# A change to a kernel

A Trainium2 kernel in Tile. Each change is traced through the code before it is run; then its result is given, and at the end why.

## The reference

~~~python
import numpy as np
def setup_inputs():
    N, E, D = 512, 65536, 1024
    return {
        "features": np.random.randn(N, D).astype(np.float32),
        "src": np.random.randint(0, N, size=(E,)).astype(np.int64),
        "dst": np.random.randint(0, N, size=(E,)).astype(np.int64),
        "w": np.random.randn(D, D).astype(np.float32),
    }
def reference(features, src, dst, w):
    N, D = features.shape
    src_feat = features[src]
    msg = src_feat @ w
    out = np.zeros((N, D), dtype=np.float32)
    np.add.at(out, dst, msg)
    return out.astype(np.float32)
import numpy as _np_drawn
_drawn = setup_inputs
def setup_inputs():
    _np_drawn.random.seed(125018694)
    return _drawn()
~~~

## The kernel

This version passes the check below.

~~~python
from contextlib import ExitStack
import concourse.bass as bass
import concourse.tile as tile
from concourse import bass_utils, mybir
from concourse._compat import with_exitstack
FP = mybir.dt.float32
FPH = mybir.dt.float16
BF = mybir.dt.bfloat16
I32 = mybir.dt.int32
U32 = mybir.dt.uint32
I16 = mybir.dt.int16
U8 = mybir.dt.uint8
F8 = mybir.dt.float8e5
ALU = mybir.AluOpType
ACTF = mybir.ActivationFunctionType
P = 128
N_NODES = 512
D = 1024
E = 65536
NCOLS = E // P
XCOLS = NCOLS + 2
CHUNKS = [64, 64, 112, 112, 104, 58]
FIRST = 2
CMAX = max(CHUNKS)
LANES = 8
WORD_BITS = (0x1F3 << 9) | 0x1DF
@with_exitstack
def kernel_body(
    ctx: ExitStack,
    tc: tile.TileContext,
    features: bass.AP,
    src: bass.AP,
    dst: bass.AP,
    w: bass.AP,
    out: bass.AP,
):
    nc = tc.nc
    N, Dm = features.shape
    E_ = src.shape[0]
    assert (N, Dm, E_) == (N_NODES, D, E), (N, Dm, E_)
    NS = N // P
    ND = Dm // P
    assert sum(CHUNKS) == XCOLS
    sb = ctx.enter_context(tc.tile_pool(name="mp_sb", bufs=1))
    psum = ctx.enter_context(tc.tile_pool(name="mp_psum", bufs=7, space=bass.MemoryType.PSUM))
    psum1 = ctx.enter_context(tc.tile_pool(name="mp_psum1", bufs=1, space=bass.MemoryType.PSUM))
    ring_ctx = tc.tile_pool(name="mp_ring", bufs=2)
    ring = ring_ctx.__enter__()
    ctx.enter_context(tc.manual_schedule())
    vec, act, pe, pool = nc.vector, nc.scalar, nc.tensor, nc.gpsimd
    src_raw = sb.tile([P, XCOLS, 2], I32, name="src_raw")
    dst_raw = sb.tile([P, XCOLS, 2], I32, name="dst_raw")
    src_v = src.rearrange("(p j) -> p j", p=P).bitcast(I32).rearrange("p (j t) -> p j t", t=2)
    dst_v = dst.rearrange("(p j) -> p j", p=P).bitcast(I32).rearrange("p (j t) -> p j t", t=2)
    starts = [sum(CHUNKS[:t]) for t in range(len(CHUNKS))]
    ca = starts[FIRST]
    nc.sync.dma_start(src_raw[:, 0:ca, :], src_v[:, 0:ca, :])
    nc.sync.dma_start(dst_raw[:, 0:ca, :], dst_v[:, 0:ca, :])
    ident = sb.tile([P, P], FPH, name="ident")
    pool.memset(ident[:], 1.0)
    pool.affine_select(ident[:], ident[:], pattern=[[-1, P]], compare_op=ALU.is_equal,
                       fill=0.0, base=0, channel_multiplier=1)
    f_sb = sb.tile([P, NS, D], FPH, name="f_sb")
    f_v = features.rearrange("(a i j) d -> i a j d", a=32, i=NS, j=4)
    for i in range(NS):
        pool.dma_start(f_sb[:, i, :], f_v[i])
    w_sb = sb.tile([P, ND, D], FPH, name="w_sb")
    w_v = w.rearrange("(m p) d -> p m d", p=P)
    pool.dma_start(w_sb[:, 0:4, 0:512], w_v[:, 0:4, 0:512])
    pool.dma_start(src_raw[:, ca:NCOLS, :], src_v[:, ca:, :])
    pool.dma_start(dst_raw[:, ca:NCOLS, :], dst_v[:, ca:, :])
    pool.dma_start(w_sb[:, 4:8, 0:512], w_v[:, 4:8, 0:512])
    pool.dma_start(w_sb[:, :, 512:D], w_v[:, :, 512:D])
    ones = sb.tile([P, ca], I32, name="ones")
    vec.memset(ones[:], 1)
    vec.memset(src_raw[:, NCOLS:XCOLS, :], -1)
    vec.memset(dst_raw[:, NCOLS:XCOLS, :], 0)
    u_t = sb.tile([P, XCOLS], I32, name="u_t")
    sh_t = sb.tile([P, XCOLS], I32, name="sh_t")
    e_t = sb.tile([P, XCOLS], I32, name="e_t")
    v_t = sb.tile([P, XCOLS], I32, name="v_t")
    vs_t = sb.tile([P, XCOLS], I32, name="vs_t")
    vd_t = sb.tile([P, ca], I32, name="vd_t")
    wi_t = sb.tile([P, XCOLS], I32, name="wi_t")
    dl_t = sb.tile([P, ca], I32, name="dl_t")
    kx_t = sb.tile([P, XCOLS, 4], I32, name="kx_t")
    lx_t = sb.tile([P, ca, 4], I32, name="lx_t")
    dk_t = sb.tile([P, XCOLS], I32, name="dk_t")
    z_t = sb.tile([P, CMAX, 4], I32, name="z_t")
    far_t = sb.tile([P, CMAX, LANES], FP, name="far_t")
    top = sb.tile([P, 1], FP, name="top")
    vec.memset(top[:], 158.0 * 8388608.0)
    bits_t = sb.tile([P, CMAX, LANES], I32, name="bits_t")
    pack_t = sb.tile([P, NCOLS], I32, name="pack_t")
    pair_t = sb.tile([P, NCOLS // 2], I32, name="pair_t")
    m_t = sb.tile([P, NCOLS // 2], I32, name="m_t")
    def codes(a, b):
        s, d = src_raw[:, a:b, 0], dst_raw[:, a:b, 0]
        vec.tensor_scalar(u_t[:, a:b], d, 1, 16, op0=ALU.logical_shift_right, op1=ALU.bitwise_and)
        vec.scalar_tensor_tensor(u_t[:, a:b], s, 12, u_t[:, a:b],
                                 op0=ALU.bitwise_and, op1=ALU.bitwise_or)
        act.activation(v_t[:, a:b], u_t[:, a:b], ACTF.Copy, bias=36.0, scale=3.0)
        vec.tensor_scalar(sh_t[:, a:b], s, 3, 3, op0=ALU.bitwise_and, op1=ALU.logical_shift_left)
        vec.tensor_scalar(e_t[:, a:b], d, 31 if b <= ca else 0x1DF, None, op0=ALU.bitwise_and)
    def values(a, b):
        if b <= ca:
            vec.tensor_tensor(vd_t[:, a:b], ones[:, a:b], e_t[:, a:b],
                              op=ALU.logical_shift_left)
        vec.tensor_tensor(vs_t[:, a:b], v_t[:, a:b], sh_t[:, a:b], op=ALU.logical_shift_left)
    def find_pairs(a, b):
        vec.scalar_tensor_tensor(pack_t[:, a:b], src_raw[:, a:b, 0], 9, dst_raw[:, a:b, 0],
                                 op0=ALU.logical_shift_left, op1=ALU.bitwise_or)
        act.activation(m_t[:, a // 2:b // 2], pack_t[:, a + 1:b:2], ACTF.Copy, bias=262144.0)
        pr = pair_t[:, a // 2:b // 2]
        vec.tensor_tensor(pr, pack_t[:, a:b:2], pack_t[:, a + 1:b:2], op=ALU.bitwise_xor)
        vec.tensor_scalar(pr, pr, WORD_BITS, None, op0=ALU.bitwise_and)
    def part_pairs(a, b):
        odd = vs_t[:, a + 1:b:2]
        vec.scalar_tensor_tensor(odd, pair_t[:, a // 2:b // 2], 0, odd,
                                 op0=ALU.not_equal, op1=ALU.mult)
    def take_out():
        mf = sb.tile([P, 1], FP, name="mf")
        mi = sb.tile([P, 1], I32, name="mi")
        vec.scalar_tensor_tensor(m_t[:], pair_t[:], 0, m_t[:], op0=ALU.is_equal, op1=ALU.mult,
                                 accum_out=mf[:])
        vec.tensor_copy(mi[:], mf[:])
        vec.tensor_scalar(src_raw[:, NCOLS:NCOLS + 1, 0], mi[:], 9, 512,
                          op0=ALU.logical_shift_right, op1=ALU.bitwise_xor)
        vec.tensor_scalar(dst_raw[:, NCOLS:NCOLS + 1, 0], mi[:], 511, None,
                          op0=ALU.bitwise_and)
    def lanes(to, key, x, k):
        act.activation(key, x, ACTF.Copy, bias=-(0.5 - 0.5 ** (k + 1)), scale=0.5 ** k)
        for l in range(0, LANES, 2):
            act.activation(to[:, :, l // 2], key, ACTF.Copy,
                           bias=-float(l + 65536 * (l + 1)), scale=65537.0)
    def s_lanes(a, b):
        lanes(kx_t[:, a:b], wi_t[:, a:b], src_raw[:, a:b, 0], 4)
    def d_lanes(a, b):
        lanes(lx_t[:, a:b], dl_t[:, a:b], dst_raw[:, a:b, 0], 6)
    def d_words(a, b):
        n = b - a
        act.activation(dk_t[:, a:b], e_t[:, a:b], ACTF.Copy, bias=-240.0)
        for l in range(0, LANES, 2):
            act.activation(z_t[:, :n, l // 2], dk_t[:, a:b], ACTF.Copy, scale=-65537.0,
                           bias=(64.0 * l + 31 - 240) * 65537 + 65536 * 65)
        act.activation(far_t[:, :n], z_t[:, :n].bitcast(I16), ACTF.Abs)
        act.activation(bits_t[:, :n], far_t[:, :n], ACTF.Relu, scale=-8388608.0, bias=top[:])
        xo = ring.tile([P, CMAX, LANES], I32, name="xo", tag="xo")
        act.activation(xo[:, :n].bitcast(U32), bits_t[:, :n].bitcast(FP), ACTF.Copy)
        return xo
    cpack_ps = psum1.tile([P, 256], FP, name="cpack_ps", padded_shape=[P, 512])
    def onehots(a, n, xo=None):
        b = a + n
        so = ring.tile([P, CMAX, 32], I32, name="so", tag="so")
        do = ring.tile([P, CMAX, 64], I32, name="do", tag="do")
        if xo is None:
            xo = ring.tile([P, CMAX, LANES], I32, name="xo", tag="xo")
            vec.scalar_tensor_tensor(
                xo[:, :n, :], lx_t[:, a:b].bitcast(I16), 0,
                vd_t[:, a:b].unsqueeze(2).broadcast_to([P, n, LANES]),
                op0=ALU.is_equal, op1=ALU.mult)
        kx = kx_t[:, a:b].bitcast(I16)
        vsb = vs_t[:, a:b].unsqueeze(2).broadcast_to([P, n, LANES])
        for p in range(32 // LANES):
            vec.scalar_tensor_tensor(
                so[:, :n, p * LANES:(p + 1) * LANES], kx, p * LANES, vsb,
                op0=ALU.is_equal, op1=ALU.mult)
        for k in range(8):
            o = do[:, :n, k * LANES:(k + 1) * LANES]
            if k <= 6:
                vec.tensor_scalar(o, xo[:, :n, :], 6 - k, 0x40404040,
                                  op0=ALU.logical_shift_left, op1=ALU.bitwise_and)
            else:
                vec.tensor_scalar(o, xo[:, :n, :], 1, 0x40404040,
                                  op0=ALU.logical_shift_right, op1=ALU.bitwise_and)
        return so, do
    def count(a, n, so, do):
        for c in range(0, n, 2):
            pe.matmul(
                cpack_ps[:],
                so[:, c:c + 2, :].bitcast(F8),
                do[:, c:c + 2, :].bitcast(F8),
                start=(a + c == 0),
                stop=(a + c == XCOLS - 2),
                perf_mode=mybir.MatmulPerfMode.DoubleRow,
                skip_group_check=True,
            )
    def idle(n):
        idle_ps = psum.tile([P, P], FP, name="idle_ps", tag="ps", padded_shape=[P, 512])
        for _ in range(n):
            pe.matmul(idle_ps[:], ident[:], ident[:], start=True, stop=True)
    ft_sb = sb.tile([P, ND, NS, P], FPH, name="ft_sb")
    fw_sb = sb.tile([P, NS, D], FPH, name="fw_sb")
    def transposes():
        for m2 in range(0, ND, 2):
            t_ps = psum.tile([P, 2, NS, P], FPH, name="t_ps", tag="ps")
            for m in range(2):
                for i in range(NS):
                    pe.transpose(t_ps[:, m, i, :], f_sb[:, i, (m2 + m) * P:(m2 + m + 1) * P],
                                 ident[:])
            act.copy(ft_sb[:, m2:m2 + 2], t_ps[:])
    def project(h, groups):
        ps = [psum.tile([P, 512], FP, name="p_ps", tag="ps") for _ in groups]
        for m in range(ND):
            for i, p_ps in zip(groups, ps):
                pe.matmul(p_ps[:], ft_sb[:, m, i, :], w_sb[:, m, h * 512:(h + 1) * 512],
                          start=(m == 0), stop=(m == ND - 1))
        for i, p_ps in zip(groups, ps):
            act.copy(fw_sb[:, i, h * 512:(h + 1) * 512], p_ps[:])
    c0 = CHUNKS[0]
    idle(72)
    codes(0, ca)
    s_lanes(0, c0)
    d_lanes(0, c0)
    find_pairs(0, ca)
    values(0, ca)
    part_pairs(0, ca)
    s_lanes(c0, ca)
    d_lanes(c0, ca)
    transposes()
    so, do = onehots(0, c0)
    count(0, c0, so, do)
    so, do = onehots(c0, ca - c0)
    spans = [(a, a + n) for a, n in zip(starts, CHUNKS)]
    s_lanes(*spans[2])
    find_pairs(ca, NCOLS)
    take_out()
    codes(ca, XCOLS)
    xos = {2: d_words(*spans[2])}
    s_lanes(*spans[3])
    values(ca, XCOLS)
    part_pairs(ca, NCOLS)
    project(0, range(NS))
    xos[3] = d_words(*spans[3])
    count(c0, ca - c0, so, do)
    for i in range(NS):
        if i == 2:
            s_lanes(*spans[4])
        project(1, [i])
    s_lanes(*spans[5])
    for t in range(FIRST, len(CHUNKS)):
        so, do = onehots(starts[t], CHUNKS[t], xos[t])
        if t + 2 < len(CHUNKS):
            xos[t + 2] = d_words(*spans[t + 2])
        count(starts[t], CHUNKS[t], so, do)
    idle(32)
    ring_ctx.__exit__(None, None, None)
    late = ctx.enter_context(tc.tile_pool(name="mp_late", bufs=1))
    cp_i = late.tile([P, 2, P], I32, name="cp_i")
    fld = late.tile([P, 4, NS, P], I32, name="fld")
    ct_sb = late.tile([P, 4, NS, P], FPH, name="ct_sb")
    accs = late.tile([P, 8], FP, name="accs")
    cp_v = cpack_ps.rearrange("p (b h lj) -> p h b lj", b=8, h=2)
    quarters = [(0, 0), (1, 0), (0, 1), (1, 1)]
    for q, (jd, lh) in enumerate(quarters):
        if jd == 0:
            vec.tensor_scalar(cp_i[:, lh].rearrange("p (b lj) -> p b lj", b=8), cp_v[:, lh],
                              32.0, None, op0=ALU.mult)
        for i in range(NS):
            vec.tensor_scalar(fld[:, q, i, :].rearrange("p (lj b) -> p lj b", b=8),
                              cp_i[:, lh].rearrange("p (b lj) -> p lj b", b=8),
                              3 * (i + 4 * jd), 7,
                              op0=ALU.logical_shift_right, op1=ALU.bitwise_and)
        act.activation(ct_sb[:, q], fld[:, q], ACTF.Copy, accum_out=accs[:, q:q + 1])
    mx_i = late.tile([P, 1], I32, name="mx_i")
    s1 = late.tile([P, 1], FP, name="s1")
    one_f = late.tile([P, 1], FP, name="one_f")
    lost = late.tile([1, 1], I32, name="lost")
    vec.memset(one_f[:], 1.0)
    vec.tensor_reduce(mx_i[:], cp_i[:], axis=mybir.AxisListType.XY, op=ALU.max)
    vec.tensor_scalar(accs[:, 4:5], mx_i[:], float(1 << 24), -4194304.0,
                      op0=ALU.is_ge, op1=ALU.mult)
    out_v = out.rearrange("(h l j r) d -> h j l r d", h=2, l=4, j=2)
    for q, (jd, lh) in enumerate(quarters):
        out_sb = late.tile([P, D], FP, name=f"out_sb{q}")
        for h in range(2):
            o_ps = psum.tile([P, 512], FP, name="o_ps", tag="ps")
            for i in range(NS):
                pe.matmul(o_ps[:], ct_sb[:, q, i, :], fw_sb[:, i, h * 512:(h + 1) * 512],
                          start=(i == 0), stop=(i == NS - 1))
            o = out_sb[:, h * 512:(h + 1) * 512]
            if h == 0:
                act.copy(o, o_ps[:])
            else:
                vec.tensor_copy(o, o_ps[:])
            nc.sync.dma_start(out_v[lh, jd][:, :, h * 512:(h + 1) * 512], o)
        if q == 0:
            vec.tensor_reduce(s1[:], accs[:, 0:5], axis=mybir.AxisListType.X, op=ALU.add)
        if q == 1:
            sum_ps = psum.tile([1, 1], FP, name="sum_ps", tag="ps", padded_shape=[P, 512])
            pe.matmul(sum_ps[:], s1[:], one_f[:], start=True, stop=True)
            vec.tensor_scalar(lost[:], sum_ps[:], float(E), None, op0=ALU.not_equal)
    flag = nc.values_load(lost[0:1, 0:1], min_val=0, max_val=1)
    with tc.If(flag > 0):
        general_path(tc, psum, features, w, out, src_raw, dst_raw)
def general_path(tc, psum, features, w, out, src_raw, dst_raw):
    nc = tc.nc
    vec, pe = nc.vector, nc.tensor
    NS, ND = N_NODES // P, D // P
    with tc.tile_pool(name="gp_sb", bufs=1) as gp:
        f32 = gp.tile([P, NS, D], FP, name="gp_f")
        nc.gpsimd.dma_start(f32[:], features.rearrange("(i p) d -> p i d", p=P))
        w32 = gp.tile([P, ND, D], FP, name="gp_w")
        nc.gpsimd.dma_start(w32[:], w.rearrange("(m p) d -> p m d", p=P))
        iota = gp.tile([P, N_NODES], FP, name="gp_iota")
        row = gp.tile([P, 1], FP, name="gp_row")
        vec.memset(iota[:], 1.0)
        vec.memset(row[:], -1.0)
        vec.tensor_tensor_scan(iota[:], iota[:], iota[:], row[:], op0=ALU.mult, op1=ALU.add)
        ks = gp.tile([P, NCOLS], FP, name="gp_ks")
        kd = gp.tile([P, NCOLS], FP, name="gp_kd")
        vec.tensor_copy(ks[:], src_raw[:, 0:NCOLS, 0])
        vec.tensor_copy(kd[:], dst_raw[:, 0:NCOLS, 0])
        zero = gp.tile([P, N_NODES], BF, name="gp_zero")
        vec.memset(zero[:], 0.0)
        c_ps = [psum.tile([P, N_NODES], FP, name=f"gp_c{i}", tag="ps") for i in range(NS)]
        for i in range(NS):
            pe.matmul(c_ps[i][:], zero[:, 0:P], zero[:], start=True, stop=False,
                      skip_group_check=True)
        so = gp.tile([P, N_NODES], BF, name="gp_so")
        do = gp.tile([P, N_NODES], BF, name="gp_do")
        with tc.For_i(0, NCOLS, 1) as c:
            vec.tensor_scalar(so[:], iota[:], ks[:, bass.ds(c, 1)], None, op0=ALU.is_equal)
            vec.tensor_scalar(do[:], iota[:], kd[:, bass.ds(c, 1)], None, op0=ALU.is_equal)
            for i in range(NS):
                pe.matmul(c_ps[i][:], so[:, i * P:(i + 1) * P], do[:], start=False, stop=False,
                          skip_group_check=True)
        for i in range(NS):
            pe.matmul(c_ps[i][:], zero[:, 0:P], zero[:], start=False, stop=True,
                      skip_group_check=True)
        c32 = gp.tile([P, NS, N_NODES], FP, name="gp_c32")
        for i in range(NS):
            vec.tensor_copy(c32[:, i, :], c_ps[i][:])
        at32 = gp.tile([P, ND, N_NODES], FP, name="gp_at")
        for m in range(ND):
            a_ps = psum.tile([P, N_NODES], FP, name="gp_aps", tag="ps")
            for i in range(NS):
                pe.matmul(a_ps[:], f32[:, i, m * P:(m + 1) * P], c32[:, i, :],
                          start=(i == 0), stop=(i == NS - 1))
            vec.tensor_copy(at32[:, m, :], a_ps[:])
        for q in range(NS):
            for h in range(2):
                o_ps = psum.tile([P, 512], FP, name="gp_ops", tag="ps")
                for m in range(ND):
                    pe.matmul(o_ps[:], at32[:, m, q * P:(q + 1) * P],
                              w32[:, m, h * 512:(h + 1) * 512],
                              start=(m == 0), stop=(m == ND - 1))
                o_sb = gp.tile([P, 512], FP, name="gp_o", bufs=2)
                vec.tensor_copy(o_sb[:], o_ps[:])
                nc.gpsimd.dma_start(out[q * P:(q + 1) * P, h * 512:(h + 1) * 512], o_sb[:])
_INS = ['features', 'src', 'dst', 'w']
_OUTS = [((512, 1024), 'float32')]
def kernel(**inputs):
    import numpy as _np
    import concourse.bacc as _bacc
    import concourse.tile as _tile
    from concourse import mybir as _mybir
    from concourse.bass_utils import run_bass_kernel_spmd as _run
    nc = _bacc.Bacc("TRN2", target_bir_lowering=False, num_devices=1)
    arrays, args = {}, []
    for name in _INS:
        a = _np.ascontiguousarray(inputs[name])
        if a.dtype.kind in "iu":
            a = a.astype(_np.int64)
        arrays[f"in_{name}_dram"] = a
        args.append(nc.dram_tensor(f"in_{name}_dram", a.shape, _mybir.dt.from_np(a.dtype), kind="ExternalInput").ap())
    for i, (shape, dtype) in enumerate(_OUTS):
        dt = _mybir.dt.from_np(_np.dtype(dtype))
        args.append(nc.dram_tensor(f"out_{i}_dram", shape, dt, kind="ExternalOutput").ap())
    with _tile.TileContext(nc) as tc:
        kernel_body(tc, *args)
    r = _run(nc, [arrays], core_ids=[0])
    got = tuple(r.results[0][f"out_{i}_dram"] for i in range(len(_OUTS)))
    return got[0]
~~~

## The check

Each version is built for the chip and then run in the instruction-level simulator with its race detector on. The run must end, and the outputs must be finite and agree with the reference within bounds. A version can fail by a data race, a semaphore race, a deadlock, NaN or inf, wrong values, a read of memory that it has not written, or a refusal by the build. The simulator fills memory that was never written with NaN and refuses most reads of bytes that still belong to an earlier tile. Tile gives a tile its slot at its first write; tiles of one tag take their slots in the order in which the code first writes them, while other ready work may be reordered; a deadlock over slots is found when the kernel is built. The race detector takes semaphore waits and drains, with what follows from them, as order. Queue order serves between TensorE's matmuls and transposes, except in the row-tile case below; on another engine it does not order a compute instruction's write after an earlier compute instruction's read, whatever the distance. It also counts as data races, when nothing orders them, two engines on one PSUM bank and 32-partition quadrant, reads included; two matmuls from different row tiles of one tiling mode into one bank and quadrant; and two Pool instructions in which different Q7 cores both read or both write the same 16 partitions, the cores being counted from each operand's start partition. A wait on an engine's compute instruction covers its earlier compute instructions. Most reads of SBUF or PSUM bytes last written under another tensor's name are refused, padding included.

## Change 1, to the kernel above

~~~diff
--- before.py
+++ after.py
@@ -19,7 +19,7 @@
 E = 65536
 NCOLS = E // P
 XCOLS = NCOLS + 2
-CHUNKS = [64, 64, 112, 112, 104, 58]
+CHUNKS = [40, 64, 112, 104, 88, 66, 40]
 FIRST = 2
 CMAX = max(CHUNKS)
 LANES = 8
@@ -60,6 +60,14 @@
     pool.memset(ident[:], 1.0)
     pool.affine_select(ident[:], ident[:], pattern=[[-1, P]], compare_op=ALU.is_equal,
                        fill=0.0, base=0, channel_multiplier=1)
+    ones = sb.tile([P, ca], I32, name="ones")
+    top = sb.tile([P, 1], FP, name="top")
+    blank = sb.tile([P, 512], FPH, name="blank")
+    pool.memset(ones[:], 1)
+    pool.memset(top[:], 158.0 * 8388608.0)
+    pool.memset(src_raw[:, NCOLS:XCOLS, :], -1)
+    pool.memset(dst_raw[:, NCOLS:XCOLS, :], 0)
+    vec.memset(blank[:], 0.0)
     f_sb = sb.tile([P, NS, D], FPH, name="f_sb")
     f_v = features.rearrange("(a i j) d -> i a j d", a=32, i=NS, j=4)
     for i in range(NS):
@@ -71,10 +79,6 @@
     pool.dma_start(dst_raw[:, ca:NCOLS, :], dst_v[:, ca:, :])
     pool.dma_start(w_sb[:, 4:8, 0:512], w_v[:, 4:8, 0:512])
     pool.dma_start(w_sb[:, :, 512:D], w_v[:, :, 512:D])
-    ones = sb.tile([P, ca], I32, name="ones")
-    vec.memset(ones[:], 1)
-    vec.memset(src_raw[:, NCOLS:XCOLS, :], -1)
-    vec.memset(dst_raw[:, NCOLS:XCOLS, :], 0)
     u_t = sb.tile([P, XCOLS], I32, name="u_t")
     sh_t = sb.tile([P, XCOLS], I32, name="sh_t")
     e_t = sb.tile([P, XCOLS], I32, name="e_t")
@@ -88,8 +92,6 @@
     dk_t = sb.tile([P, XCOLS], I32, name="dk_t")
     z_t = sb.tile([P, CMAX, 4], I32, name="z_t")
     far_t = sb.tile([P, CMAX, LANES], FP, name="far_t")
-    top = sb.tile([P, 1], FP, name="top")
-    vec.memset(top[:], 158.0 * 8388608.0)
     bits_t = sb.tile([P, CMAX, LANES], I32, name="bits_t")
     pack_t = sb.tile([P, NCOLS], I32, name="pack_t")
     pair_t = sb.tile([P, NCOLS // 2], I32, name="pair_t")
@@ -186,9 +188,9 @@
                 skip_group_check=True,
             )
     def idle(n):
-        idle_ps = psum.tile([P, P], FP, name="idle_ps", tag="ps", padded_shape=[P, 512])
+        idle_ps = psum.tile([P, 512], FP, name="idle_ps", tag="ps")
         for _ in range(n):
-            pe.matmul(idle_ps[:], ident[:], ident[:], start=True, stop=True)
+            pe.matmul(idle_ps[:], blank[:, 0:P], blank[:], start=True, stop=True)
     ft_sb = sb.tile([P, ND, NS, P], FPH, name="ft_sb")
     fw_sb = sb.tile([P, NS, D], FPH, name="fw_sb")
     def transposes():
@@ -208,10 +210,10 @@
         for i, p_ps in zip(groups, ps):
             act.copy(fw_sb[:, i, h * 512:(h + 1) * 512], p_ps[:])
     c0 = CHUNKS[0]
-    idle(72)
-    codes(0, ca)
+    idle(14)
     s_lanes(0, c0)
     d_lanes(0, c0)
+    codes(0, ca)
     find_pairs(0, ca)
     values(0, ca)
     part_pairs(0, ca)
@@ -243,7 +245,7 @@
         if t + 2 < len(CHUNKS):
             xos[t + 2] = d_words(*spans[t + 2])
         count(starts[t], CHUNKS[t], so, do)
-    idle(32)
+    idle(5)
     ring_ctx.__exit__(None, None, None)
     late = ctx.enter_context(tc.tile_pool(name="mp_late", bufs=1))
     cp_i = late.tile([P, 2, P], I32, name="cp_i")
@@ -251,45 +253,74 @@
     ct_sb = late.tile([P, 4, NS, P], FPH, name="ct_sb")
     accs = late.tile([P, 8], FP, name="accs")
     cp_v = cpack_ps.rearrange("p (b h lj) -> p h b lj", b=8, h=2)
+    out_v = out.rearrange("(h l c r) d -> h c r l d", h=2, l=4, c=2)
     quarters = [(0, 0), (1, 0), (0, 1), (1, 1)]
-    for q, (jd, lh) in enumerate(quarters):
-        if jd == 0:
-            vec.tensor_scalar(cp_i[:, lh].rearrange("p (b lj) -> p b lj", b=8), cp_v[:, lh],
-                              32.0, None, op0=ALU.mult)
-        for i in range(NS):
-            vec.tensor_scalar(fld[:, q, i, :].rearrange("p (lj b) -> p lj b", b=8),
-                              cp_i[:, lh].rearrange("p (b lj) -> p lj b", b=8),
-                              3 * (i + 4 * jd), 7,
-                              op0=ALU.logical_shift_right, op1=ALU.bitwise_and)
-        act.activation(ct_sb[:, q], fld[:, q], ACTF.Copy, accum_out=accs[:, q:q + 1])
     mx_i = late.tile([P, 1], I32, name="mx_i")
     s1 = late.tile([P, 1], FP, name="s1")
     one_f = late.tile([P, 1], FP, name="one_f")
     lost = late.tile([1, 1], I32, name="lost")
+    junk = late.tile([P, NS * P], FPH, name="junk")
+    o_ps = {}
+    def convert(lh):
+        vec.tensor_scalar(cp_i[:, lh].rearrange("p (b lj) -> p b lj", b=8), cp_v[:, lh],
+                          32.0, None, op0=ALU.mult)
+    def fields(q):
+        jd, lh = quarters[q]
+        for i in range(NS):
+            vec.tensor_scalar(fld[:, q, i, :].rearrange("p (j b l) -> p j b l", j=4, b=8),
+                              cp_i[:, lh].rearrange("p (b l j) -> p j b l", b=8, l=4),
+                              3 * (i + 4 * jd), 7,
+                              op0=ALU.logical_shift_right, op1=ALU.bitwise_and)
+    def cast(q):
+        act.activation(ct_sb[:, q], fld[:, q], ACTF.Copy, accum_out=accs[:, q:q + 1])
+    def product(q, a, b):
+        o_ps[q, a] = psum.tile([P, b - a], FP, name="o_ps", tag="ps", padded_shape=[P, 512])
+        for i in range(NS):
+            pe.matmul(o_ps[q, a][:], ct_sb[:, q, i, :], fw_sb[:, i, a:b],
+                      start=(i == 0), stop=(i == NS - 1))
+    def deliver(eng, q, a, b, queue=nc.sync):
+        jd, lh = quarters[q]
+        o = late.tile([P, b - a], FP, name=f"o{q}_{a}")
+        (act.copy if eng is act else vec.tensor_copy)(o[:], o_ps[q, a][:])
+        queue.dma_start(out_v[lh, jd][:, :, a:b], o[:])
     vec.memset(one_f[:], 1.0)
+    convert(0)
+    fields(0)
+    for i in range(NS):
+        act.copy(ct_sb[:, 0, i, :], fld[:, 0, i, :])
+    product(0, 0, 512)
+    product(0, 512, D)
+    fields(1)
+    cast(1)
+    act.activation(junk[:], ct_sb[:, 0], ACTF.Copy, accum_out=accs[:, 0:1])
+    product(1, 0, 512)
+    product(1, 512, D)
+    deliver(vec, 0, 0, 512)
+    deliver(act, 0, 512, D)
+    convert(1)
+    fields(2)
+    cast(2)
+    product(2, 0, 512)
+    product(2, 512, D)
+    deliver(vec, 1, 0, 512)
+    deliver(act, 1, 512, D)
+    fields(3)
+    cast(3)
     vec.tensor_reduce(mx_i[:], cp_i[:], axis=mybir.AxisListType.XY, op=ALU.max)
     vec.tensor_scalar(accs[:, 4:5], mx_i[:], float(1 << 24), -4194304.0,
                       op0=ALU.is_ge, op1=ALU.mult)
-    out_v = out.rearrange("(h l j r) d -> h j l r d", h=2, l=4, j=2)
-    for q, (jd, lh) in enumerate(quarters):
-        out_sb = late.tile([P, D], FP, name=f"out_sb{q}")
-        for h in range(2):
-            o_ps = psum.tile([P, 512], FP, name="o_ps", tag="ps")
-            for i in range(NS):
-                pe.matmul(o_ps[:], ct_sb[:, q, i, :], fw_sb[:, i, h * 512:(h + 1) * 512],
-                          start=(i == 0), stop=(i == NS - 1))
-            o = out_sb[:, h * 512:(h + 1) * 512]
-            if h == 0:
-                act.copy(o, o_ps[:])
-            else:
-                vec.tensor_copy(o, o_ps[:])
-            nc.sync.dma_start(out_v[lh, jd][:, :, h * 512:(h + 1) * 512], o)
-        if q == 0:
-            vec.tensor_reduce(s1[:], accs[:, 0:5], axis=mybir.AxisListType.X, op=ALU.add)
-        if q == 1:
-            sum_ps = psum.tile([1, 1], FP, name="sum_ps", tag="ps", padded_shape=[P, 512])
-            pe.matmul(sum_ps[:], s1[:], one_f[:], start=True, stop=True)
-            vec.tensor_scalar(lost[:], sum_ps[:], float(E), None, op0=ALU.not_equal)
+    deliver(vec, 2, 0, 512)
+    vec.tensor_reduce(s1[:], accs[:, 0:5], axis=mybir.AxisListType.X, op=ALU.add)
+    product(3, 0, 512)
+    sum_ps = psum.tile([1, 1], FP, name="sum_ps", tag="ps", padded_shape=[P, 512])
+    pe.matmul(sum_ps[:], s1[:], one_f[:], start=True, stop=True)
+    product(3, 512, 768)
+    product(3, 768, D)
+    deliver(act, 2, 512, D)
+    vec.tensor_scalar(lost[:], sum_ps[:], float(E), None, op0=ALU.not_equal)
+    deliver(vec, 3, 0, 512)
+    deliver(act, 3, 512, 768, act)
+    deliver(vec, 3, 768, D)
     flag = nc.values_load(lost[0:1, 0:1], min_val=0, max_val=1)
     with tc.If(flag > 0):
         general_path(tc, psum, features, w, out, src_raw, dst_raw)
@@ -331,23 +362,27 @@
         c32 = gp.tile([P, NS, N_NODES], FP, name="gp_c32")
         for i in range(NS):
             vec.tensor_copy(c32[:, i, :], c_ps[i][:])
-        at32 = gp.tile([P, ND, N_NODES], FP, name="gp_at")
-        for m in range(ND):
+        at32 = gp.tile([P, ND * N_NODES], FP, name="gp_at")
+        with tc.For_i(0, ND, 1) as m:
             a_ps = psum.tile([P, N_NODES], FP, name="gp_aps", tag="ps")
+            fm = gp.tile([P, NS, P], FP, name="gp_fm")
+            vec.tensor_copy(fm[:], f32[:, :, bass.ds(m * P, P)])
             for i in range(NS):
-                pe.matmul(a_ps[:], f32[:, i, m * P:(m + 1) * P], c32[:, i, :],
+                pe.matmul(a_ps[:], fm[:, i, :], c32[:, i, :],
                           start=(i == 0), stop=(i == NS - 1))
-            vec.tensor_copy(at32[:, m, :], a_ps[:])
-        for q in range(NS):
-            for h in range(2):
+            vec.tensor_copy(at32[:, bass.ds(m * N_NODES, N_NODES)], a_ps[:])
+        at_v = at32.rearrange("p (m n) -> p m n", m=ND)
+        with tc.For_i(0, N_NODES, P) as r:
+            ar = gp.tile([P, ND, P], FP, name="gp_ar")
+            vec.tensor_copy(ar[:], at_v[:, :, bass.ds(r, P)])
+            with tc.For_i(0, D, 512) as h:
                 o_ps = psum.tile([P, 512], FP, name="gp_ops", tag="ps")
                 for m in range(ND):
-                    pe.matmul(o_ps[:], at32[:, m, q * P:(q + 1) * P],
-                              w32[:, m, h * 512:(h + 1) * 512],
+                    pe.matmul(o_ps[:], ar[:, m, :], w32[:, m, bass.ds(h, 512)],
                               start=(m == 0), stop=(m == ND - 1))
-                o_sb = gp.tile([P, 512], FP, name="gp_o", bufs=2)
+                o_sb = gp.tile([P, 512], FP, name="gp_o")
                 vec.tensor_copy(o_sb[:], o_ps[:])
-                nc.gpsimd.dma_start(out[q * P:(q + 1) * P, h * 512:(h + 1) * 512], o_sb[:])
+                nc.gpsimd.dma_start(out[bass.ds(r, P), bass.ds(h, 512)], o_sb[:])
 _INS = ['features', 'src', 'dst', 'w']
 _OUTS = [((512, 1024), 'float32')]
 def kernel(**inputs):
~~~

### Trace

1. The diff, hunk by hunk.
- `CHUNKS` becomes seven chunks; touches `ca`, `c0`, `spans`, `CMAX`, ring tags `so`, `do`, `xo`.
- Memsets of `ones`, `top` and the two tail columns of `src_raw`/`dst_raw` move to `pool`; new tile `blank`, zeroed on `vec`.
- Two hunks remove the old `vec` memsets.
- `idle` writes a full bank from `blank`; counts become 14 and 5.
- `codes(0, ca)` moves after `s_lanes`/`d_lanes`.
- Tail: new `out_v` and `fld` orders, `junk`, nine `o_ps` tiles plus `sum_ps` on tag `ps`, one DMA on `act`.
- `general_path`: static loops become `For_i` loops with `fm`, `ar`, `bass.ds`.

2. Chunks. 40+64+112+104+88+66+40 = 514 = `XCOLS`. Starts are 0, 40, 104, 216, 320, 408, 474, all even, so `count` pairs columns correctly and `stop` fires at 474+38 = 512 = `XCOLS - 2`. `ca` = 104, `CMAX` stays 112, so the ring keeps its size. `find_pairs(104, 512)` covers pairs 52..255, joining 0..51.

3. Does the seventh chunk get its lane keys? `kx_t` is written only by `s_lanes`, through `lanes(kx_t[:, a:b], ...)`. The calls are `s_lanes(0, c0)` 0..40, `s_lanes(c0, ca)` 40..104, `spans[2]` 104..216, `spans[3]` 216..320, `spans[4]` 320..408, `spans[5]` 408..474. With six chunks `spans[5]` ended at 514; now it ends at 474. The loop `for t in range(FIRST, len(CHUNKS))` runs t = 2..6. Its body calls `onehots`, `d_words` and `count`, not `s_lanes`. The diff context shows the loop tail unchanged, and no hunk touches the `s_lanes(*spans[5])` line. At t = 6, `onehots(474, 40, xos[6])` reads `kx = kx_t[:, a:b].bitcast(I16)`, columns 474..514. No instruction writes them. The read is certain on every schedule.

4. What does that read give? `kx_t` lives in `sb`, allocated at the start with no earlier tile in its place, so these bytes are never-written memory filled with NaN. They are read as int16 and fed to `is_equal` against 0, 8, 16, 24. A NaN pattern cut into int16 halves is finite: 0x7FC00000 gives halves 0 and 32704; an all-ones pattern gives -1. The compare yields 0 or 1, times `vsb`, so `so` holds finite words with bytes from `vs_t`. No NaN propagates. The check lists a read of unwritten memory as a failure; whether the simulator stops here or only supplies the fill is not settled by the printed lines. Both branches are followed.

5. If the read passes. With halves -1: `so` is zero for the chunk, 38×128 = 4864 edges plus the taken-out column are uncounted, the sum of `accs` is below `E`, and `lost` = 1. With halves 0 and 32704: four of eight lanes match at p = 0, each edge counts four times, the sum is above `E` or fields carry over; again `lost` = 1. So `tc.If(flag > 0)` runs `general_path`, which recounts from `src_raw[:, 0:NCOLS, 0]` and rewrites all of `out`. That path is built to repair miscounts, so a correct result is possible on this branch.

6. `general_path`, now executed. `iota` comes from the scan: state·1+1 from -1 gives 0..511. `c_ps[i]` holds C[src, dst]. Loop m = 0..7: `fm` = `f32[:, :, m*128..]`, `a_ps` = sum over i of `fm[:, i]ᵀ c32[:, i]`, written to `at32` at m·512; m = 7 ends at 4096. Loop r = 0, 128, 256, 384: `ar` = `at_v[:, :, r..r+128]`; h = 0, 512: `o_ps` = Σ_m `ar[:, m]ᵀ w32[:, m, h..]`, shape [128, 512], stored to the matching block of `out`. The indexing is right. `ks[:, bass.ds(c, 1)]` is a pointer scalar at a register offset, and `w32[:, m, bass.ds(h, 512)]` is a moving operand at one; the Trainium skill does not say whether the builder accepts the second, nor a step of P in nested loops. This stays an open build risk. SBUF: `gp` gains `fm` 2 KiB and `ar` 4 KiB and loses 2 KiB of `o_sb`; `late` gains 1 KiB of `junk`; `blank` adds 1 KiB while `ones`, `vd_t`, `dl_t`, `lx_t` shrink. Growth is small.

7. Ring tag `xo`, two slots. `d_words` for t+2 is written after `onehots(t)`: xos[4] takes xos[2]'s slot, xos[5] xos[3]'s, xos[6] xos[4]'s, each after its reader in code order. `t + 2 < 7` gives xos[6] at t = 4. `d_words(474, 514)` reads `e_t`, written to 514 by `codes(ca, XCOLS)`. The destination side is complete; only the source side of step 3 is short.

8. Pool memsets. Each operand starts at partition 0, so core k writes partitions 16k..16k+15 in every one; no two cores share a group. The tail columns 512..514 are disjoint from the DMA ranges. `take_out` overwrites column 512 on `vec` after the Pool memset, an overlapping write that Tile orders with a semaphore. `s_lanes` and `d_lanes` read only `src_raw`/`dst_raw`, so moving `codes` after them loses no producer.

9. `idle`. Output 512 fp32 columns, one bank; `blank` is written whole before the read.

10. Output order. Old: column `lj*8+b` with lj = 4l+j maps to row `h l j r`, r = (j2, b)... with `lj` outer: partition = l·32 + j·8 + b, DRAM dims (l 4, r 32), r = j·8+b. New: partition = j·32 + b·4 + l, DRAM dims (r 32, l 4), index r·4+l = (j·8+b)·4+l = j·32+b·4+l. The two agree. `r` = 512/(2·4·2) = 32.

11. `accs[:, 0]` is now written from `ct_sb[:, 0]` through `junk`, the same sum of small integers; columns 1..4 are written before `s1`.

12. PSUM tag `ps`, seven slots, ten tiles. Order: q0a, q0b, q1a, q1b, q2a, q2b, q3a, `sum_ps`, q3b, q3c. q0 and q1 are delivered before q3a is written, so at most six are live. Each tile has one reading engine, and live tiles hold separate banks, which keeps to the Trainium skill's page "PSUM — Partial Sum Buffer", where two engines on one bank and quadrant collide. No slot cycle and no collision.

13. Weighing. The build risk of step 6 would come first but is only possible. The read of `kx_t[:, 474:514]` is certain and is met in the last trip of the count loop. The check names a read of unwritten memory as a failure, so this is the expected first fault. If the simulator only supplies the fill, steps 5 and 6 lead to the fallback and a likely pass, though its 512-trip loop could still fail. Forecast: failure by the unwritten read.

Verdict before the run: it reads memory that it has not written, or goes out of bounds (chance of passing: 24 in 100).

### Result

The version read memory that it had not written, or went out of bounds.

~~~text
RuntimeError: Attempt to read data for sbuf tensor kx_t_103 (id: 22) accessed memory that's uninitialized
~~~

## Trying a fix

Step 3 found this fault: the message's kx_t_103 is the tile `kx_t`, whose columns 474 to 514 no `s_lanes` call writes. The repair must compute the source keys for every chunk from 5 on, after `take_out`. The destination side already covers chunk 6.

~~~diff
--- before.py
+++ after.py
@@ -240,5 +240,6 @@
             s_lanes(*spans[4])
         project(1, [i])
-    s_lanes(*spans[5])
+    for span in spans[5:]:
+        s_lanes(*span)
     for t in range(FIRST, len(CHUNKS)):
         so, do = onehots(starts[t], CHUNKS[t], xos[t])
~~~

The loop writes `kx_t` over 408..474 and 474..514, so all 514 columns are covered before the count loop reads them. It adds no tile and no ring slot, and `wi_t` already has `XCOLS` columns. The tail columns of `src_raw` are set by the Pool memset and `take_out` beforehand. The build has already accepted the new fallback loops. What remains is a fault in the rearranged tail that the first one hid, whose column order and seven PSUM slots appear consistent. Chance of passing: 88 in 100.

The patched version passed the check.

The pass confirms that no read in the run meets unwritten bytes of `kx_t`; the patched version was not run on a chip. The patch cures the fault: chunk 6 gets keys computed from its own source nodes. It gives up no part of the change and adds the five ScalarE activations of one more `lanes` call. The same call could stand inside the count loop, ahead of `onehots`. Whether the run entered `general_path` is not shown.

## Why change 1 failed

The rule that decides the case comes from the message: a VectorE read of uninitialized SBUF stops the run, even when it only feeds a compare. In the passing kernel `s_lanes(*spans[5])` was safe, because with six chunks `spans[5]` was (456, 514) and reached `XCOLS`.

On a chip, stale keys would miscount the 4864 edges of columns 474..512 plus the taken-out column; the `lost` flag would likely send the kernel into `general_path`, but that is not run, so harm to the output is not settled.

The trace in hindsight. Step 3 decided it and holds.

The result settles the doubt of steps 4 and 13: the simulator stops at the read and does not just supply the fill. Step 5 rested on guessed fill patterns, and no run tested its fallback branch with the missing keys. The build risk of step 6 is settled for the build: the run reached the simulator, so `w32[:, m, bass.ds(h, 512)]` and the nested loops were accepted.

To carry over. When the length of a chunk list changes, list every call that indexes it by a literal, such as `spans[5]`, and compare the columns those calls write with the columns read by loops bounded by `len(CHUNKS)`.
